# A change to a kernel

A Trainium2 kernel in Tile. Each change is traced through the code before it is run; then its result is given, and at the end why.

## The inputs

From the reference program:

~~~python
D_MODEL = 1024
BATCH = 1
SEQ = 2048
DEPTH = 2
N_A_LAYERS = DEPTH // 2
N_B_LAYERS = DEPTH - N_A_LAYERS
LRU_WIDTH = D_MODEL * 3 // 2
LRU_BLOCKS = 16
LRU_BLOCK_W = LRU_WIDTH // LRU_BLOCKS
CONV_WIDTH = 4
LRU_C = 8.0
N_Q_HEADS = 16
N_KV_HEADS = 2
GROUP = N_Q_HEADS // N_KV_HEADS
HEAD_DIM = 64
ATT_WIDTH = N_Q_HEADS * HEAD_DIM
WINDOW = 128
BLOCK = 128
EPS = 1e-6
kernel_name = "yoco_rglru_swa_sink_alibi_trunk"
_drawn_inputs = setup_inputs
def setup_inputs(seed: int = 0) -> dict:
    key = jax.random.key(seed)
    ks = jax.random.split(key, 20)
    nA, nB, R, D = N_A_LAYERS, N_B_LAYERS, LRU_WIDTH, D_MODEL
    f32 = jnp.float32
    nrm = lambda k, shape, s: jax.random.normal(k, shape, f32) * s
    x = jax.random.normal(ks[0], (BATCH, SEQ, D), f32)
    a_norm_g = 1.0 + nrm(ks[1], (nA, D), 0.02)
    a_w_in = nrm(ks[2], (nA, D, 2 * R), D ** -0.5)
    a_conv_w = nrm(ks[3], (nA, CONV_WIDTH, R), CONV_WIDTH ** -0.5)
    a_conv_b = nrm(ks[4], (nA, R), 0.01)
    a_gate_r_w = nrm(ks[5], (nA, LRU_BLOCKS, LRU_BLOCK_W, LRU_BLOCK_W), LRU_BLOCK_W ** -0.5)
    a_gate_r_b = nrm(ks[6], (nA, R), 0.01)
    a_gate_i_w = nrm(ks[7], (nA, LRU_BLOCKS, LRU_BLOCK_W, LRU_BLOCK_W), LRU_BLOCK_W ** -0.5)
    a_gate_i_b = nrm(ks[8], (nA, R), 0.01)
    a8 = jax.random.uniform(ks[9], (nA, R), f32, 0.9, 0.999)
    a0 = a8 ** (1.0 / LRU_C)
    a_lambda = jnp.log(a0) - jnp.log1p(-a0)
    a_w_out = nrm(ks[10], (nA, R, D), R ** -0.5)
    kv_norm_g = 1.0 + nrm(ks[11], (D,), 0.02)
    w_kv = nrm(ks[12], (D, 2 * N_KV_HEADS * HEAD_DIM), D ** -0.5)
    k_norm_g = 1.0 + nrm(ks[13], (HEAD_DIM,), 0.02)
    b_norm_g = 1.0 + nrm(ks[14], (nB, D), 0.02)
    b_w_in = nrm(ks[15], (nB, D, 2 * ATT_WIDTH), D ** -0.5)
    q_norm_g = 1.0 + nrm(ks[16], (nB, HEAD_DIM), 0.02)
    sinks = nrm(ks[17], (nB, N_Q_HEADS), 0.5)
    b_w_out = nrm(ks[18], (nB, ATT_WIDTH, D), ATT_WIDTH ** -0.5)
    return {"x": x, "a_norm_g": a_norm_g, "a_w_in": a_w_in, "a_conv_w": a_conv_w,
            "a_conv_b": a_conv_b, "a_gate_r_w": a_gate_r_w, "a_gate_r_b": a_gate_r_b,
            "a_gate_i_w": a_gate_i_w, "a_gate_i_b": a_gate_i_b, "a_lambda": a_lambda,
            "a_w_out": a_w_out, "kv_norm_g": kv_norm_g, "w_kv": w_kv, "k_norm_g": k_norm_g,
            "b_norm_g": b_norm_g, "b_w_in": b_w_in, "q_norm_g": q_norm_g, "sinks": sinks,
            "b_w_out": b_w_out}
def setup_inputs(seed=0):
    import zlib
    import numpy as np
    out = dict(_drawn_inputs(seed))
    spreads = {}
    factors = {'a_norm_g': 5.232,
     'a_gate_r_b': 8.0,
     'a_gate_i_b': 8.0,
     'kv_norm_g': 8.0,
     'k_norm_g': 8.0,
     'b_norm_g': 8.0,
     'q_norm_g': 8.0,
     'sinks': 64.0}
    for name, (base, spread) in spreads.items():
        noise = np.random.default_rng([zlib.crc32(name.encode()), seed]).standard_normal(out[name].shape)
        drawn = base * np.exp(spread * noise) if base else spread * noise
        out[name] = __import__('jax').numpy.asarray(drawn.astype(out[name].dtype))
    for name, factor in factors.items():
        out[name] = (out[name] * factor).astype(out[name].dtype)
    return out
~~~

## The kernel

This version passes the check below. Parts that the changes do not touch are left out, as marked.

~~~python
import itertools
import math
from contextlib import ExitStack
import numpy as np
import concourse.bass as bass
import concourse.tile as tile
from concourse import mybir
from concourse.masks import make_identity
from concourse._compat import with_exitstack
F32 = mybir.dt.float32
F16 = mybir.dt.float16
BF16 = mybir.dt.bfloat16
I32 = mybir.dt.int32
U32 = mybir.dt.uint32
AF = mybir.ActivationFunctionType
ALU = mybir.AluOpType
AX = mybir.AxisListType
P = 128
S = 2048
D = 1024
R = 1536
NB = S // P
KD = D // P
KR = R // P
CH = 512
NCH = S // CH
NTRI = 4
HEADS = 16
HD = 64
EPS = 1e-6
# ... lines 31 to 42 stand in the diff
FIRST = ((0, 1), (1, 2), (2, 4))
OUT_PLANNED = 2
WEIGHT = 30
TABLE = 0
WO_NS = 1200
RANKA = (2, 6, 6, 4, 5, 6, 2, 3, 4, 4, 6, 6)
FIRST_RANK = (3, 3, 2, 4, 5, 6, 5)
X_RING = (0, 1, 4)
HL_RING = (2, 3, 5)
LN2_15 = 15.0 * math.log(2.0)
ACT_, DVE_, POOL_, SP_, PE_ = range(5)
WAKE = 60
class Flag:
    def __init__(self, plan):
        self.plan, self.t, self.queue = plan, None, []
    def set(self):
        self.t = self.plan.now
        for chain, rank in self.queue:
            self.plan.step(chain, rank, self.t)
class Plan:
    def __init__(self, direct=False, weight=0, table_cost=1280):
        self.now = 0.0
        self.free = [0.0] * 5
        self.port = [0.0] * 5
        self.dma = 0.0
        self.direct = direct
        self.weight = weight
        self.table_cost = table_cost
        self.table = None
        self.asks = []
        self.n = 0
    def go(self, chain, rank):
        self.step(chain, rank, self.now + WAKE)
    def step(self, chain, rank, t, e=None):
        now, self.now = self.now, t
        r = next(chain, None)
        while r is not None and not isinstance(r, Flag) and r[0] is None:
            self.n += 1
            self.asks.append((t + r[1], rank, self.n, chain, (None, 0)))
            self.now = now
            return
        if isinstance(r, Flag):
            if r.t is None:
                r.queue.append((chain, rank))
            else:
                self.n += 1
                self.asks.append((max(t, r.t), rank, self.n, chain, (None, 0)))
        elif r is not None:
            self.n += 1
            if e == r[0] and self.direct:
                t = self.free[e]
            self.asks.append((t, rank, self.n, chain, r))
        self.now = now
# ... lines 96 to 112 left out
    def run(self, streams, slack=0):
        heads = [next(s, None) for s in streams]
        while True:
            pe = self.free[PE_]
            best = None
            for i, h in enumerate(heads):
# ... lines 119 to 125 left out
            if ask is None or best is not None and best[0] < self.begin(ask) + (ask[4][0] != PE_):
                t, i = best
                self.free[PE_] = t + heads[i][1]
                self.now = self.free[PE_] + (170 if heads[i][1] else 0)
                heads[i] = next(streams[i], None)
# ... lines 131 to 143 left out
        assert all(h is None for h in heads), "the plan is stuck"
@with_exitstack
def trunk(ctx, tc, x, wA, gw, par, gains, woA, wkv, wB, woB, vec, alib, out):
# ... lines 147 to 158 left out
    id16 = cp.tile([P, P], F16, name="id16")
# ... lines 160 to 164 left out
    mhalf = cp.tile([P, HEADS], F32, name="mhalf")
# ... lines 166 to 173 left out
    def pst(shape, dt, tag, name, bufs):
        return psum[0].tile(shape, dt, tag=tag, name=name, bufs=bufs)
    cnt = [0]
    def uniq(s):
        cnt[0] += 1
        return f"{s}_{cnt[0]}"
    def f2_turn(mx, n):
        tp = pst([n, P], F32, "tp", uniq("f2t"), 2)
        pe.transpose(tp, mx, id32)
        return tp
    def f2_round(tp, n):
        m1 = xp.tile([n, 1], F32, tag="f2m", name=uniq("f2m"), bufs=2)
        dve.tensor_reduce(m1, tp, AX.X, ALU.max)
        m2 = xp.tile([n, 1], F32, tag="f2n", name=uniq("f2n"), bufs=2)
        dve.tensor_scalar(m2, m1, 1e-30, None, ALU.max)
        m3 = xp.tile([n, 1], F32, tag="f2o", name=uniq("f2o"), bufs=2)
        dve.tensor_scalar(m3.bitcast(U32), m2.bitcast(U32), 0x7F800000, None, ALU.bitwise_and)
        dg = xp.tile([n, n], F32, tag="f2d", name=uniq("f2d"), bufs=2)
        dve.tensor_scalar(dg, id32[:n, :n], m3, None, ALU.mult)
        return dg
    def f2_back(dg, n):
        bp = pst([P, n], F32, "tp", uniq("f2b"), 2)
        pe.matmul(bp, ones[:n, :], dg, start=True, stop=True)
        return bp
    def floor2_apart(mx, n, keep, t1, t2):
        for _ in range(t1):
            yield 1
        with tc.issue_after(lastmm[0].ins):
            tp = f2_turn(mx, n)
        yield 1
        dg = f2_round(tp, n)
# ... lines 205 to 220 left out
    def col(name, n=1):
        return tmp[0].tile([P, n], F32, tag=f"{name}{n}", name=uniq(name), bufs=2)
    def mm(o, lhsT, rhs, start, stop):
        lastmm[0] = pe.matmul(o, lhsT, rhs, start=start, stop=stop, skip_group_check=True)
# ... lines 225 to 227 left out
    def wtile(name):
        return wp.tile([P, 2, 3072], F16, tag="W", name=name, bufs=4)
# ... lines 230 to 238 left out
    def split_flat(src, scale, hi, lo):
        act.activation(hi, src, AF.Copy, scale=scale)
        dve.scalar_tensor_tensor(lo, src, scale, hi, ALU.mult, ALU.subtract)
# ... lines 242 to 267 left out
    xnT = [(xk if c > 1 else xp).tile([P, 2 * KD * CH], F16, name=f"xnT{c}") for c in range(NCH)]
# ... lines 269 to 273 left out
    py, sy, cA = (xp.tile([P, NCH], F32, name=n) for n in ("py", "sy", "cA"))
    plan = Plan(True, WEIGHT, TABLE)
    flag = lambda: Flag(plan)
    rings = {}
    BUFS = dict(W=4, st=3, mm=6, tp=2, u=3, xc=4, hl=4, b3=2, gs=4, ri0=4, ri1=4, q=3, h=2, gw=2, f2=1)
    def take(tag):
        r = rings.setdefault(tag, [])
        f = None
        while len(r) >= BUFS[tag] and r[-BUFS[tag]] is not f:
            f = r[-BUFS[tag]]
            yield f
        r.append(flag())
# ... lines 286 to 288 left out
        plan.dma = t
        return t - plan.now
    def take_p1(tag, shape, dt=F32):
        f = yield from take(tag)
        return f, p1.tile(shape, dt, tag=tag, name=uniq(tag), bufs=BUFS[tag])
    class Fetch:
        def __init__(self, shape, src, rank):
            self.landed = flag()
            plan.go(self.steps(shape, src), rank)
        def steps(self, shape, src):
            self.free = yield from take("st")
            yield SP_, 450
            self.t = p1.tile(shape, F32, tag="st", name=uniq("st"), bufs=BUFS["st"])
            nc.sync.dma_start(self.t, src)
            yield None, landing(P * shape[-1] * (shape[1] if len(shape) > 2 else 1) / 256)
# ... lines 304 to 308 left out
    def floor2_steps(mx, n, keep, slack=300):
        lock = yield from take("f2")
        free = yield from take("tp")
# ... lines 312 to 314 left out
        tp = f2_turn(mx, n)
        yield DVE_, 700
        dg = f2_round(tp, n)
        free.set()
        free = yield from take("tp")
# ... lines 320 to 334 left out
    def split_lo(src, scale, hi, lo, done, ns):
        yield DVE_, ns, 1
        dve.scalar_tensor_tensor(lo, src, scale, hi, ALU.mult, ALU.subtract)
# ... lines 338 to 343 left out
    def split_part_steps(part, W, st, pw, rank):
# ... lines 345 to 349 left out
        w = wtile(uniq("w")).rearrange("p a (k c) -> p a k c", k=KD)
# ... lines 351 to 359 left out
    def split_gates_steps(W, load, pw, rank):
# ... lines 361 to 366 left out
        W["freeg"], w = yield from take_p1("gw", [P, 2, 2, GCOLS], F16)
# ... lines 368 to 376 left out
    def scales_x(g, W):
# ... lines 378 to 390 left out
        cw = xp.tile([P, 3, 5], F32, tag="cwS", name=uniq("cwS"), bufs=2)
# ... lines 392 to 446 left out
    def mm_slot():
        r = rings.setdefault("mm", [])
        f = None
        while len(r) >= BUFS["mm"] and r[-BUFS["mm"]] is not f:
            f = r[-BUFS["mm"]]
            yield [f], 0
        r.append(flag())
        return r[-1]
    def proj(W, part, j, c, name):
        free = yield from mm_slot()
        o = pst([P, CH], F32, "mm", uniq(name), BUFS["mm"])
        w = W["w%d" % part]
        n = 0
        for wi, xi in PASSES:
            f = W["lo%d" % part] if wi else W["hi%d" % part]
            for k0 in range(0, KD, 4):
                yield f[k0 : k0 + 4], 864
                for k in range(k0, k0 + 4):
                    mm(o, w[:, wi, k, j * P : (j + 1) * P], xnV[c][:, xi, k, :], n == 0, n == 3 * KD - 1)
                    n += 1
        return o, free
    def proj_first(W):
        fr = []
        for _ in range(3):
            f = yield from mm_slot()
            fr.append(f)
        o = [pst([P, CH], F32, "mm", uniq("pu"), BUFS["mm"]) for _ in range(3)]
        w = W["w0"]
        for i, (b0, b1) in enumerate(FIRST):
            cs = slice(b0 * P, b1 * P)
            d = max(65, (b1 - b0) * P / 2.4)
            for n, (wi, xi) in enumerate(PASSES):
                for k in range(KD):
                    need = [(x_lo if xi else x_hi)[b] for b in range(b0, b1)] + [W["lo0" if wi else "hi0"][k]]
                    yield need, 3 * d
                    for j in range(3):
                        mm(
# ... lines 484 to 518 left out
    class Unit:
        def __init__(self, u):
# ... lines 521 to 525 left out
            self.xf, self.hf, self.gf, self.qf = ({} for _ in range(4))
# ... lines 527 to 537 left out
    def inx(un, j, o, free):
# ... lines 539 to 544 left out
        act.copy(u[:, 3:], o)
# ... lines 546 to 566 left out
        un.hf[j], hl = yield from take_p1("hl", [P, 2, CH], F16)
        yield ACT_, 620
        act.copy(hl[:, 0], xc)
# ... lines 570 to 573 left out
        (pool if j in LO_POOL else dve).tensor_tensor(hl[:, 1], xc, hl[:, 0], ALU.subtract)
        un.hls[j] = hl
        if un.b3 is None:
            un.b3 = 0
            un.b3f, un.b3 = yield from take_p1("b3", [P, 2, CH], F16)
        while not hasattr(un, "b3f"):
            yield None, 100
        yield SP_, 100
        r = slice(32 * j, 32 * j + 32)
# ... lines 583 to 585 left out
    def gates(un):
# ... lines 587 to 589 left out
        for w in range(2):
            fr, o = [], []
            for j in range(3):
                f = yield from mm_slot()
                fr.append(f)
                o.append(pst([P, CH], F32, "mm", uniq("pr"), BUFS["mm"]))
                yield [], 648
                for n, (wi, xi) in enumerate(PASSES):
                    mm(o[j], gt[:, wi, w, j * P : (j + 1) * P], hls[j][:, xi], n == 0, False)
            yield [], 670
            for n, (wi, xi) in enumerate(PASSES):
                for j in range(3):
                    r = slice(32 * j, 32 * j + 32)
                    mm(o[j][r], gt[0:96, wi, w, 384 + 32 * j : 416 + 32 * j], b3[0:96, xi], False, n == 2)
# ... lines 604 to 610 left out
    def tables(un):
# ... lines 612 to 633 left out
        for j in range(3):
            un.qf[j], q = yield from take_p1("q", [P, CH])
# ... lines 636 to 660 left out
    def recur(un, j):
# ... lines 662 to 669 left out
        un.qf[j].set()
# ... lines 671 to 709 left out
        landed, free = flag(), flag()
# ... lines 711 to 735 left out
    def first_norm(b):
        xb = xb0[b]
        yield x0_f[b]
        f0, hi = yield from take_p1("ri0", [P, D], F16)
        f1, lo = yield from take_p1("ri1", [P, D], F16)
# ... lines 741 to 745 left out
        dve.scalar_tensor_tensor(lo, xb, r10, hi, ALU.mult, ALU.subtract)
        x0free[b].set()
        plan.go(first_turn(b, 1, lo, f1), FIRST_RANK[2])
    def first_turn(b, w, src, fl):
        free = yield from take("tp")
        tp = pst([P, KD, P], F16, "tp", uniq("xt"), BUFS["tp"])
        yield PE_, 620
        for k in range(KD):
            pe.transpose(tp[:, k], src[:, k * P : (k + 1) * P], id16)
        dest = xnV[0][:, w, :, b * P : (b + 1) * P]
        if w == 0:
            yield ACT_, 1000
            act.copy(dest, tp)
        else:
            yield DVE_, 690
            dve.tensor_copy(dest, tp)
# ... lines 762 to 764 left out
    def norm_steps(xb, lo):
        yield ACT_, 1250
        ss = xp.tile([P, 1], F32, tag="nss", name=uniq("ss"), bufs=4)
        act.activation(lo.bitcast(BF16), xb, AF.Square, accum_out=ss)
        yield POOL_, 190, 1
        var = xp.tile([P, 1], F32, tag="nvar", name=uniq("var"), bufs=4)
        pool.tensor_scalar(var, ss, 1.0 / D, EPS, ALU.mult, ALU.add)
        yield POOL_, 575
        rs = xp.tile([P, 1], F32, tag="nrs", name=uniq("rs"), bufs=4)
        pool.tensor_tensor(rs, var, mhalf[:, 0:1], ALU.pow)
        yield POOL_, 220, 1
        r10 = xp.tile([P, 1], F32, tag="nr10", name=uniq("r10"), bufs=4)
# ... lines 777 to 860 left out
    def norm_chain():
        for p in range(NB - 4):
# ... lines 863 to 870 left out
            xb, t = xb0[X_RING[p % 3]], xb0[HL_RING[p % 3]].bitcast(F16)
# ... lines 872 to 876 left out
            dve.scalar_tensor_tensor(lo, xb, r10, hi, ALU.mult, ALU.subtract)
# ... lines 878 to 897 left out
    def w_out():
# ... lines 899 to 902 left out
        for k, ld in enumerate(wo_loads(rank)):
# ... lines 904 to 916 left out
        for k, ld in enumerate(wo_loads(rank)):
            if k % 3 == 0:
                yield from take("W")
                wo.append(wtile(uniq("wo")).rearrange("p a (k c) -> p a k c", k=3))
# ... lines 921 to 950 left out
    def out_parts(b):
# ... lines 952 to 964 left out
        dve.scalar_tensor_tensor(yh[1], yb, sc, yh[0], ALU.mult, ALU.subtract)
        yparts_f[b].set()
    def out_products(b):
        yb, xb, yh = out_views(b)
        o, fr = [], []
        for lo, hi in ((0, 9), (9, KR)):
            for n in range(2):
                if lo == 0:
                    f = yield from mm_slot()
                    fr.append(f)
                    o.append(pst([P, CH], F32, "mm", uniq("po"), BUFS["mm"]))
                for t in range(lo, hi):
                    yield [yparts_f[b], wo_f[t]], 648
                    for yi, wi in PASSES:
                        mm(
# ... lines 980 to 985 left out
        left = [2]
        for n in range(2):
            plan.go(out_add(b, n, o[n], fr[n], xb, left), RANKA[11])
    def out_add(b, n, o, free, xb, left):
# ... lines 990 to 993 left out
        left[0] -= 1
        if left[0] == 0:
# ... lines 996 to 1000 left out
    plan.go(first_weights([Fetch([P, 4, 384], wsrc(0, 0, h), 0) for h in range(2)]), FIRST_RANK[0])
# ... lines 1002 to 1017 left out
    wq = [bw.tile([P, 2, 2, 2 * D], F16, name=f"wq{i}") for i in range(4)]
    wk = bw.tile([P, 2, KD, 256], F16, name="wk")
    vecs = bw.tile([P, 144], F32, name="vecs")
    xT = [bw.tile([P, 2 * KD, P], F16, name=f"xT{i}") for i in range(2)]
    nc.sync.dma_start(vecs, vec)
    pBs = bw.tile([P, 4], F32, name="pBs")
    pB = {k: pBs[:, i : i + 1] for i, k in enumerate(("kv", "q", "g", "o"))}
    swb = bw.tile([P, 1], F32, name="swb")
    def out_block(b):
# ... lines 1027 to 1030 left out
        o = [pst([P, CH], F32, "mm", uniq("po"), 6) for _ in range(2)]
        for lo, hi in ((0, 9), (9, KR)):
            for n in range(2):
                i = 0
                for t in range(lo, hi):
                    for yi, wi in PASSES:
                        mm(
# ... lines 1038 to 1048 left out
    def ahead(loads, n):
        q, loads = [], list(loads)
        for _ in range(len(loads)):
            while len(q) <= n and loads:
                q.append(loads.pop(0)())
# ... lines 1054 to 1070 left out
    def prep_B():
# ... lines 1072 to 1074 left out
        for i, st in enumerate(ahead(kv_loads + wB_loads + woB_loads, 3)):
# ... lines 1076 to 1084 left out
        tiles = ahead(kv_loads + wB_loads, 3)
# ... lines 1086 to 1097 left out
            dve.tensor_scalar(gsb[h], gain[:, 2 * KD :], inv[:, h + 1 : h + 2], 16384.0, ALU.mult, ALU.mult)
        for i in range(2 + 2 * KD):
            if i:
                st = next(tiles)
            if i < 2:
                for j in range(4):
                    k = 4 * i + j
                    split_flat(st[:, j], gsk[:, k : k + 1], wk[:, 0, k], wk[:, 1, k])
            else:
                k, h = (i - 2) // 2, i % 2
                v = wq[k // 2][:, :, k % 2, h * D : (h + 1) * D]
                split_flat(st, gsb[h][:, k : k + 1], v[:, 0], v[:, 1])
            yield 1
    wspool = ExitStack()
    ws = wspool.enter_context(tc.tile_pool(name="ws", bufs=1))
    def orow(wi, k):
        i = 2 * (k % 4) + wi
        return xnT[2 + k // 4][:, i * D : (i + 1) * D]
    def ws_load(k):
        st = ws.tile([P, D], F32, tag="ws", name=uniq("ws"), bufs=2)
        nc.sync.dma_start(st, woB[k * P : (k + 1) * P, :])
        return st
    def prep_out():
        for k, st in enumerate(ahead([lambda k=k: ws_load(k) for k in range(KD)], 1)):
            yield 1
            split_flat(st, swb, orow(0, k), orow(1, k))
            yield 1
    def y_scales(c0, c1):
        n = c1 - c0
        ym = col("ym", n)
        dve.tensor_reduce(ym, ymx[:, c0:c1], AX.X, ALU.max)
        yield from floor2_apart(ym, n, py[:, c0:c1], 4, 6)
        iy = col("iy", n)
        dve.reciprocal(iy, py[:, c0:c1])
        dve.tensor_scalar(sy[:, c0:c1], iy, 16384.0, None, ALU.mult)
        dve.tensor_scalar(cA[:, c0:c1], py[:, c0:c1], pwo, 2.0**-28, ALU.mult, ALU.mult)
    side = itertools.chain(y_scales(2, NCH), prep_B(), prep_out())
    for b in range(OUT_PLANNED, NB):
        for _ in out_block(b):
            run_side(side, 2, LATE5)
        if b == NB - 3:
            drain(side)
            fx = ws.tile([P, D], F32, tag="ws", name="fx", bufs=2)
            nc.sync.dma_start(fx, x1D[0])
            fh = ws.tile([P, D], F32, tag="ws", name="fh", bufs=2).bitcast(F16)
            normalize(fx, fh[:, 0:D], fh[:, D : 2 * D])
            flip(fh, xT[0])
    wspool.close()
    xpool.close()
    psA.close()
    psum[0] = ctx.enter_context(tc.tile_pool(name="psB", bufs=1, space=bass.MemoryType.PSUM, reuse_waits="tile"))
    p3 = ctx.enter_context(tc.tile_pool(name="p3", bufs=1, reuse_waits="tile"))
    tmp[0] = p3
# ... lines 1151 to 1157 stand in the diff
    ph1 = p3.tile([P, 2 * D], F16, name="ph1")
    phS = [t.rearrange("p (w h n) -> p w h n", w=2, h=8) for t in (wC_[:, 4 * D : 6 * D], ph1)]
    xhl = ppx[:, 0 : 2 * D]
    pTs = [ppx[:, 2 * n * D : 2 * (n + 1) * D].rearrange("p (w h n) -> p w h n", w=2, h=8) for n in (1, 2)]
    gg = p3.tile([P, HD], F32, name="gg")
    dve.scalar_tensor_tensor(gg, vecs[:, 0:64], 0.125, vecs[:, 64:128], ALU.mult, ALU.mult)
    ggm = p3.tile([P, 1], F32, name="ggm")
    dve.tensor_reduce(ggm, gg, AX.X, ALU.max, apply_absolute_value=True)
    dve.tensor_scalar(ggm, ggm, 2.0**-20, None, ALU.max)
    pgg = p3.tile([P, 1], F32, name="pgg")
    dve.tensor_scalar(pgg.bitcast(U32), ggm.bitcast(U32), 0x7F800000, None, ALU.bitwise_and)
    igg = p3.tile([P, 1], F32, name="igg")
    dve.reciprocal(igg, pgg)
    gk = p3.tile([P, HD], F32, name="gk")
    dve.tensor_scalar(gk, gg, igg, 2048.0, ALU.mult, ALU.mult)
    qsc = p3.tile([P, HEADS], F32, name="qsc")
    ssc = p3.tile([P, HEADS], F32, name="ssc")
    for h in range(0, HEADS, 2):
        pool.memset(qsc[:, h : h + 2], 2.0 ** (4 + h // 2))
        pool.memset(ssc[:, h : h + 2], 2.0 ** -(15 + h // 2))
    dve.tensor_scalar(ssc, ssc, pgg, None, ALU.mult)
    iss = p3.tile([P, 1], F32, name="iss")
    dve.tensor_scalar(iss, igg, 2.0**15, None, ALU.mult)
    al = p3.tile([P, 2 * P], F32, name="al")
    nc.sync.dma_start(al, alib)
    dve.tensor_scalar(al, al, iss, None, ALU.mult)
    negt = p3.tile([P, P], F32, name="negt")
    pool.affine_select(negt, ones, [[1, P]], ALU.is_gt, 0.0, base=0, channel_multiplier=-1)
    mask = p3.tile([P, P], I32, name="mask")
    dve.tensor_copy(mask, negt)
    dve.tensor_scalar(negt, negt, NEG, None, ALU.mult)
    def eps_of(key, name):
        i = p3.tile([P, 1], F32, name=name + "i")
        dve.reciprocal(i, pB[key])
        e = p3.tile([P, 1], F32, name=name)
        dve.tensor_scalar(i, i, 2.0**24, None, ALU.mult)
        dve.tensor_tensor(e, i, i, ALU.mult)
        dve.tensor_scalar(e, e, EPS, None, ALU.mult)
        return e
    epsk = eps_of("kv", "epsk")
    epsq = eps_of("q", "epsq")
    gscB = p3.tile([P, 1], F32, name="gscB")
    dve.tensor_scalar(gscB, pB["g"], 2.0**-24, None, ALU.mult)
    cB = p3.tile([P, 1], F32, name="cB")
    dve.tensor_scalar(cB, pB["o"], pB["kv"], 2.0**-31, ALU.mult, ALU.mult)
    st = [dict() for _ in range(NB)]
    bsf = lambda n: slice(8 * n, 8 * n + 8)
    flag = lambda: Flag(plan)
    plan = Plan()
    F = {k: [flag() for _ in range(NB)] for k in ("x1", "xT", "kT", "vt", "qT", "gs", "yT", "yfree", "yh", "q", "proj", "out")}
    H = {k: [flag() for _ in range(2 * NB)] for k in ("s", "cut", "pT", "pU", "sums", "gsr", "pv")}
    ring = {"mm": [], "s": [], "po": []}
    def slot(kind, bufs):
        r = ring[kind]
        return [r[-bufs]] if len(r) >= bufs else []
    def taken(kind):
        ring[kind].append(flag())
        return ring[kind][-1]
    def proj3(o, xt, w, n0, n1, nk=KD):
        d = 4 * (n1 - n0) / 2.4
        i = 0
        for xi, wi in PASSES:
            for k in range(nk):
                if i and i % 4 == 0:
                    yield [], d
# ... lines 1223 to 1230 stand in the diff
    def qrow(wi, k):
        return wq[k // 2][:, wi, k % 2, :]
    def kvrow(wi, k):
        return wk[:, wi, k, :]
    def project(b):
        xt = xT[b % 2]
        yield from product([F["xT"][b]], [P, 256], xt, kvrow, 0, 256, KD, lambda o, f: plan.go(kv_chain(b, o, f), RANK[3]))
        st[b]["qparts"] = [flag() for _ in range(2)]
        for n in range(2):
            yield from product(
                [], [P, CH], xt, qrow, n * CH, n * CH + CH, KD, lambda o, f, n=n: plan.go(q_part(b, n, o, f), RANK[4])
            )
        plan.go(q_chain(b), RANK[5])
    def project_gate(b):
        xt = xT[b % 2]
        st[b]["gs"] = gsS[b % 2]
        st[b]["gparts"] = [flag() for _ in range(2)]
        for n in range(2):
            yield from product(
                [],
                [P, CH],
                xt,
                qrow,
                D + n * CH,
                D + n * CH + CH,
                KD,
                lambda o, f, n=n: plan.go(g_part(b, n, o, f), RANK[6]),
            )
        F["proj"][b].set()
    def finish(b):
        d = st[b]
        parts = d["parts"]
        nk = KD // parts
        for p in range(parts):
            for n in range(2):
                yt = d["yTt"][:, 2 * p * nk : 2 * (p + 1) * nk]
                yield from product(
                    [],
                    [P, CH],
                    yt,
                    lambda wi, k: orow(wi, p * nk + k),
                    n * CH,
                    n * CH + CH,
                    nk,
                    lambda o, f, n=n, p=p: plan.go(x_add(b, n, p, o, f), RANK[7]),
                )
            if p + 1 < parts:
                yield [d["yTp"]], 0
        F["out"][b].set()
    def scores(b, n):
        d = st[b]
        yield [F["qT"][b], F["kT"][b]], 0
        if n == 0:
            for k in ("rl", "lsum", "mr", "mt", "bi", "sk"):
# ... lines 1285 to 1303 stand in the diff
        d = st[b]
        i = 2 * b + n
        yield [F["vt"][b], H["pT"][i]], 0
        plan.go(scale_gate(b, n), RANK[1])
        vt = d["vt"]
        for q4 in range(2):
            for k, p in enumerate((pTs[n], phS[n])):
                yield (slot("po", 2) if k == 0 else [H["pU"][i]]), 300
                if k == 0:
                    o = pst([P, 4, 2, HD], F32, "po", uniq("po"), 2)
                    free = taken("po")
                for w in range(2):
                    for j in range(4):
                        h = 4 * q4 + j
                        of = o[:, j, 0] if w else o[:, j].rearrange("p a d -> p (a d)")
                        v = vt[:, k, n, 0] if w else vt[:, k, n].rearrange("p a d -> p (a d)")
                        mm(of, p[:, w, h], v, k + w + j == 0, k == 1 and w == 1)
            plan.go(y_part(b, n, q4, o, free), RANK[2])
            if q4 == 0:
                yield GAPS[1]
        H["pv"][i].set()
    def attention():
        for b in range(NB):
            g = TIMES[min(b, 1) if b < NB - 2 else b - NB + 4]
            steps = [scores(b, 0), scores(b, 1), values(b, 0)]
            if b:
                steps.insert(1 if b < NB - 1 else 2, values(b - 1, 1))
            for step, more in zip(steps, g):
                yield from step
                yield more
        yield from values(NB - 1, 1)
    def others():
        seq = [("project", 0), ("gate", 0)]
        for b in range(NB):
            if b + 1 < NB:
                seq += [("project", b + 1), ("gate", b + 1)]
            if b:
                seq.append(("finish", b - 1))
        for i, late in reversed(list(enumerate(LATER))):
            j = seq.index(("finish", NB - 1 - len(LATER) + i))
            seq.insert(j + late, seq.pop(j))
        for kind, b in seq + [("finish", NB - 1)]:
            if kind == "finish":
                yield [F["yT"][b]], 0
            yield from {"project": project, "gate": project_gate, "finish": finish}[kind](b)
    passed, due = [0.0, False], []
    def first_stream():
        target = 0.0
        for item in itertools.chain([LEAD], attention()):
            if isinstance(item, tuple):
                yield item
                continue
            target += item
            if not passed[1] and passed[0] < target:
                due.append((target, flag()))
                yield [due[-1][1]], 0
    def second_stream():
        for head in others():
            yield head
            passed[0] += head[1]
            while due and due[0][0] <= passed[0]:
                due.pop(0)[1].set()
        passed[1] = True
        for _, f in due:
            f.set()
    LANDS = {"turn": (2450, 2350), "keys": (1250, 1150), "block": (2900, 1600)}
    queue = [0.0]
    def landing(kind):
        least, rate = LANDS[kind]
        queue[0] = max(plan.now + least, queue[0] + rate)
# ... lines 1374 to 1384 stand in the diff
            pe.transpose(tp[:, i], src[:, i * P : (i + 1) * P], id16)
        if engine == DVE_:
            yield DVE_, 60 + 80 * n
            dve.tensor_copy(dest, tp[:, 0:n])
        else:
            yield ACT_, 200 + 100 * n
            act.copy(dest, tp[:, 0:n])
        free.set()
        done.set()
    def fetch_chain(b):
        if b >= 4:
            yield st[b - 4]["stored"]
        yield SP_, 300
        xb = p3.tile([P, D], F32, tag="x1", name=uniq("x1"), bufs=4)
        nc.sync.dma_start(xb, x1D[b])
        st[b]["x1"] = xb
        yield None, landing("block")
        F["x1"][b].set()
    def norm_chain():
        for b in range(1, NB):
            yield F["x1"][b]
            xb = st[b]["x1"]
            hi, lo = xhl[:, 0:D], xhl[:, D : 2 * D]
            yield ACT_, 1250
            ss = col("ss")
            act.activation(lo.bitcast(BF16), xb, AF.Square, accum_out=ss)
            yield DVE_, 160, 1
            var = col("var")
            dve.tensor_scalar(var, ss, 1.0 / D, EPS, ALU.mult, ALU.add)
            yield POOL_, 560
            rs = col("rs")
            pool.tensor_tensor(rs, var, mhalf[:, 0:1], ALU.pow)
            yield DVE_, 160, 1
            r10 = col("r10")
            dve.tensor_scalar(r10, rs, 1024.0, None, ALU.mult)
            yield ACT_, 1150
            act.activation(hi, xb, AF.Copy, scale=r10)
            yield DVE_, 1280, 1
            dve.scalar_tensor_tensor(lo, xb, r10, hi, ALU.mult, ALU.subtract)
            if b >= 2:
                yield F["proj"][b - 2]
            yield SP_, 2000
            flip(xhl, xT[b % 2])
            yield None, 2600
            F["xT"][b].set()
    def kv_chain(b, kv, free):
        d = st[b]
        yield ACT_, 650
        kn = p3.tile([P, 2, HD], F32, tag="kn", name=uniq("kn"), bufs=1)
        kss = col("kss", 2)
        for h in range(2):
            act.activation(kn[:, h], kv[:, h * 64 : h * 64 + 64], AF.Square, accum_out=kss[:, h : h + 1])
        yield DVE_, 230, 1
        kva = col("kva", 2)
        dve.tensor_scalar(kva, kss, 1.0 / HD, epsk, ALU.mult, ALU.add)
        yield POOL_, 720
        rk = col("rk", 2)
        pool.tensor_tensor(rk, kva, mhalf[:, 0:2], ALU.pow)
        yield DVE_, 500
        for h in range(2):
            dve.scalar_tensor_tensor(kn[:, h], kv[:, h * 64 : h * 64 + 64], rk[:, h : h + 1], gk, ALU.mult, ALU.mult)
        yield ACT_, 270
        v32 = p3.tile([P, 2, HD], F32, tag="v32", name=uniq("v32"), bufs=2)
        act.activation(v32, kv[:, 128:256].rearrange("p (h d) -> p h d", h=2), AF.Copy, scale=2.0**-21)
        d["v32"] = v32
        free.set()
        plan.go(v_chain(b), RANK[10])
        yield ACT_, 500
        kd = p3.tile([P, 2, 2, 2, HD], F16, tag="kd", name=uniq("kd"), bufs=1)
        for r in range(2):
            act.copy(kd[:, :, 0, r], kn)
        yield POOL_, 900, 1
        for r in range(2):
            pool.tensor_tensor(kd[:, :, 1, r], kn, kd[:, :, 0, 0], ALU.subtract)
        if b >= 2:
            yield H["s"][2 * b - 3]
        yield SP_, 1200
        kt = p3.tile([P, 2, 2, 2, P], F16, tag="kT", name=uniq("kT"), bufs=2)
        flip(kd.rearrange("p h w r d -> p (h w r d)"), kt.rearrange("p h w r n -> p (h w) r n")[:, :, 1, :])
        d["kT"] = kt
        yield None, landing("keys")
        yield POOL_, 620, 1
        if b == 0:
            pool.memset(kt[:, :, :, 0, :], 0.0)
        else:
            pool.tensor_copy(kt[:, :, :, 0, :], st[b - 1]["kT"][:, :, :, 1, :])
        F["kT"][b].set()
    def v_chain(b):
        d = st[b]
        v32 = d["v32"]
        if b >= 2:
            yield H["pv"][2 * b - 3]
        yield ACT_, 280
        vt = p3.tile([P, 2, 2, 2, HD], F16, tag="vt", name=uniq("vt"), bufs=2)
        act.copy(vt[:, 0, :, 0], v32)
        yield POOL_, 880, 1
        vd = p3.tile([P, 2, HD], F32, tag="vd", name=uniq("vd"), bufs=1)
        pool.tensor_tensor(vt[:, 0, :, 1], v32, vt[:, 0, :, 0], ALU.subtract)
        if b == 0:
            pool.tensor_scalar(vd, v32, -1.0, None, ALU.mult)
        else:
            pool.tensor_tensor(vd, st[b - 1]["v32"], v32, ALU.subtract)
        yield ACT_, 290
        act.copy(vt[:, 1, :, 0], vd)
        yield POOL_, 430, 1
        pool.tensor_tensor(vt[:, 1, :, 1], vd, vt[:, 1, :, 0], ALU.subtract)
        d["vt"] = vt
        F["vt"][b].set()
# ... lines 1493 to 1499 stand in the diff
        act.copy(sl, o)
        free.set()
        st[b]["qparts"][n].set()
    def q_chain(b):
# ... lines 1504 to 1511 stand in the diff
        yield DVE_, 230, 1
        qva = col("qva", HEADS)
        dve.tensor_scalar(qva, qss, 1.0 / HD, epsq, ALU.mult, ALU.add)
        yield POOL_, 2920
        rq = col("rq", HEADS)
        pool.tensor_tensor(rq, qva, mhalf, ALU.pow)
        yield POOL_, 220, 1
        rq2 = col("rq2", HEADS)
        pool.tensor_tensor(rq2, rq, qsc, ALU.mult)
# ... lines 1521 to 1535 stand in the diff
            for i, e in enumerate((ACT_, DVE_)):
                plan.go(turn(qf[:, i * D : (i + 1) * D], qT[:, KD * i : KD * (i + 1)], KD, e, fs[i]), RANK[5])
            yield fs[0]
            yield fs[1]
            F["q"][b].set()
        else:
            flip(qf, qT)
            F["q"][b].set()
            yield None, landing("turn")
        F["qT"][b].set()
    def g_part(b, n, o, free):
        if b >= 2:
            yield F["yfree"][b - 2]
        yield ACT_, 690, 0, "silu"
        act.activation(st[b]["gs"][:, n * CH : n * CH + CH], o, AF.Silu, scale=gscB)
        free.set()
        st[b]["gparts"][n].set()
    def evacuate(b, n, hp, o, free, left):
        s, d = sS, st[b]
        sl = s[:, 2 * hp : 2 * hp + 2]
        if b:
            yield H["cut"][2 * b + n - 2]
        yield ACT_, 350
        act.copy(sl, o[:, :, P:])
        yield DVE_, 440
        dve.copy_predicated(sl, mask.unsqueeze(1).to_broadcast([P, 2, P]), o[:, :, 0:P])
        free.set()
        if b == 0:
            yield DVE_, 330, 1
            dve.tensor_tensor(sl, sl, negt.unsqueeze(1).to_broadcast([P, 2, P]), ALU.add)
        yield DVE_, 440, 1
        for i in range(2):
            h = 2 * hp + i
            m = d["mr"][:, h : h + 1]
            dve.tensor_tensor_reduce(s[:, h], s[:, h], al[:, i * P : (i + 1) * P], 1.0, -3.4e38, ALU.add, ALU.max, m)
        left[0] -= 1
        if left[0] == 0:
            plan.go(softmax(b, n), RANK[11])
    def softmax(b, n):
        s, d = sS, st[b]
        hs, i = bsf(n), 2 * b + n
        mr, mt, bi, sk, lsum, rl = (d[k][:, hs] for k in ("mr", "mt", "bi", "sk", "lsum", "rl"))
        vec = vecs[:, 128 + 8 * n : 136 + 8 * n]
        yield DVE_, 500, 1
        dve.tensor_tensor(mt, mr, ssc[:, hs], ALU.mult)
        dve.tensor_tensor(mt, mt, vec, ALU.max)
        dve.tensor_scalar(bi, mt, -1.0, LN2_15, ALU.mult, ALU.add)
        for h in range(8 * n, 8 * n + 8):
            yield ACT_, 480, 0, "exp"
            act.activation(
                s[:, h],
                s[:, h],
                AF.Exp,
                bias=d["bi"][:, h : h + 1],
                scale=ssc[:, h : h + 1],
                accum_out=d["lsum"][:, h : h + 1],
            )
        plan.go(row_sums(b, n), RANK[12])
        ph, pT = phS[n], pTs[n]
        if b:
            yield H["pv"][i - 2]
        yield DVE_, 700, 1
        dve.tensor_copy(ph[:, 0], s[:, hs])
        fs = [flag() for _ in range(2)]
        if b in TURNED[1]:
            plan.go(turn(ph[:, 0].rearrange("p h n -> p (h n)"), pT[:, 0], KD, ACT_, fs[0]), RANK[11])
        yield DVE_, 1220, 1
        dve.tensor_tensor(ph[:, 1], s[:, hs], ph[:, 0], ALU.subtract)
        H["cut"][i].set()
        if b in TURNED[1]:
            plan.go(turn(ph[:, 1].rearrange("p h n -> p (h n)"), pT[:, 1], KD, DVE_, fs[1]), RANK[11])
            yield fs[0]
            yield fs[1]
        else:
            yield SP_, 1900
            flip(ph.rearrange("p w h n -> p (w h n)"), pT.rearrange("p w h n -> p (w h) n"))
            yield None, landing("turn")
        H["pT"][i].set()
        for w in range(2):
            yield POOL_, 1090, 1
            pool.affine_select(ph[:, w], pT[:, w], [[0, 8], [-1, P]], ALU.is_gt, 0.0, base=0, channel_multiplier=1)
        H["pU"][i].set()
    def row_sums(b, n):
        d = st[b]
        hs, i = bsf(n), 2 * b + n
        mr, mt, bi, sk, lsum, rl = (d[k][:, hs] for k in ("mr", "mt", "bi", "sk", "lsum", "rl"))
        vec = vecs[:, 128 + 8 * n : 136 + 8 * n]
        yield DVE_, 160, 1
        dve.tensor_tensor(sk, vec, bi, ALU.add)
# ... lines 1625 to 1639 left out
    def y_part(b, n, q4, o, free):
# ... lines 1641 to 1645 left out
        act.copy(yv, o[:, :, 1])
# ... lines 1647 to 1649 left out
        if q4 == 1 and (n == 1 or st[b]["parts"] == 2):
            plan.go(gate_chain(b, n if st[b]["parts"] == 2 else 0), RANK[13])
    def gate_chain(b, i):
# ... lines 1653 to 1672 left out
        co = p3.tile([P, 1], F32, tag="co", name=uniq("co"), bufs=4)
        dve.tensor_tensor(co, pyb, cB, ALU.mult)
        d.setdefault("co", []).append(co)
# ... lines 1676 to 1681 left out
        if b in TURNED[2] and i == 0:
            d["yTt"] = p3.tile([P, 2 * KD, P], F16, tag="yT", name=uniq("yT"), bufs=2)
# ... lines 1684 to 1687 left out
        if b in TURNED[2]:
            plan.go(turn(yh[:, 0:n], d["yTt"][:, i * m : i * m + m // 2], m // 2, ACT_, fs[0]), RANK[13])
        yield DVE_, 1285 / parts, 1
        dve.scalar_tensor_tensor(yh[:, n : 2 * n], yi, syb, yh[:, 0:n], ALU.mult, ALU.subtract)
        if i == parts - 1:
            F["yfree"][b].set()
        if b in TURNED[2]:
            plan.go(turn(yh[:, n : 2 * n], d["yTt"][:, i * m + m // 2 : (i + 1) * m], m // 2, DVE_, fs[1]), RANK[13])
# ... lines 1696 to 1698 left out
        else:
# ... lines 1700 to 1702 left out
            if i == 0:
                d["yTt"] = p3.tile([P, 2 * KD, P], F16, tag="yT", name=uniq("yT"), bufs=2)
# ... lines 1705 to 1709 left out
    def x_add(b, n, p, o, free):
        d = st[b]
        sl = d["x1"][:, n * CH : n * CH + CH]
        yield DVE_, 740
        dve.scalar_tensor_tensor(sl, o, d["co"][p], sl, ALU.mult, ALU.add)
        free.set()
        if d["parts"] == 2:
            if p == 1:
                yield SP_, 300
                nc.sync.dma_start(out[b * P : (b + 1) * P, n * CH : n * CH + CH], sl)
# ... lines 1720 to 1728 left out
    for b in range(NB):
        plan.go(fetch_chain(b), RANK[8])
    plan.go(norm_chain(), RANK[9])
# ... lines 1732 to 1734 left out
def _layout(inputs):
# ... lines 1736 to 1738 left out
    for g in range(NTRI):
        for i, w in enumerate((wr, wi)):
# ... lines 1741 to 1747 left out
    for g in range(NTRI):
        for j in range(3):
            m = iter(range(96 * (4 * g + j), 96 * (4 * g + j + 1)))
            for r in range(P):
                perm.append(96 * (4 * g + 3) + r if r // 32 == j else next(m))
# ... lines 1753 to 1763 left out
    slopes = np.exp2(-8.0 * np.arange(1, HEADS + 1, dtype=np.float32) / HEADS).astype(np.float32)
# ... lines 1765 to 1780 left out
def kernel(**inputs):
# ... lines 1782 to 1785 left out
    for name, a in _layout(inputs).items():
        a = np.ascontiguousarray(a)
        arrays[f"in_{name}_dram"] = a
        args.append(
            nc.dram_tensor(f"in_{name}_dram", a.shape, mybir.dt.from_np(a.dtype), kind="ExternalInput").ap()
        )
    for i, (shape, dtype) in enumerate(_OUTS):
        dt = mybir.dt.from_np(np.dtype(dtype))
        args.append(nc.dram_tensor(f"out_{i}_dram", shape, dt, kind="ExternalOutput").ap())
# ... lines 1795 to 1798 left out
~~~

## The check

Each version is built for the chip and then run in the instruction-level simulator with its race detector on. The run must end, and the outputs must be finite and agree with the reference within bounds. A version can fail by a data race, a semaphore race, a deadlock, NaN or inf, wrong values, a read of memory that it has not written, or a refusal by the build. The simulator fills memory that was never written with NaN and refuses most reads of bytes that still belong to an earlier tile. Tile gives a tile its slot at its first write; tiles of one tag take their slots in the order in which the code first writes them, while other ready work may be reordered; a deadlock over slots is found when the kernel is built.

## Change 1, to the kernel above

~~~diff
--- before.py
+++ after.py
@@ -31,12 +31,13 @@
 GCOLS = 480
 NEG = -3.0e38
 LEAD = 4247
-PAIR, GAPS = 440, (200, 0)
+PAIR, LOWS, GAPS = 220, 620, (150, 0)
 TIMES = ((2559, 5094, 34030, 39052), (1700, 8506, 3406, 7647), (33135, 3406, 20406, 28900), (0, 50171, 12765, 21253))
 LATER = (3, 0, 4)
 RANK = (4, 5, 3, 0, 2, 4, 0, 4, 3, 1, 5, 3, 5, 0)
 SLACK = 800
 TURNED = ((0,), (15,), (14, 15))
+MM_B, S_B = 2, 4
 LATE5 = 200
 LO_POOL = (1, 2)
 PREP_AT = (2, 1, 0, 3)
@@ -1151,7 +1152,8 @@
     wA_, wB_, wC_, ppx = (wtile(n).rearrange("p a b -> p (a b)") for n in ("sq", "qy", "gg", "ppx"))
     sS = wA_[:, 0 : 4 * D].bitcast(F32).rearrange("p (h n) -> p h n", h=HEADS)
     qnS = wA_[:, 4 * D : 6 * D].bitcast(F32).rearrange("p (h d) -> p h d", h=HEADS)
-    qhS = wB_[:, 0 : 2 * D].rearrange("p (h r d) -> p h r d", h=HEADS, r=2)
+    qhS = wB_[:, 0 : 2 * D].rearrange("p (h x d) -> p h x d", h=HEADS // 2, x=4)
+    qparts = (qhS[:, :, 0:4:3], qhS[:, :, 1:3])
     yS = wB_[:, 2 * D : 4 * D].bitcast(F32)
     yhl = wB_[:, 4 * D : 6 * D]
     gsS = [wC_[:, 2 * i * D : 2 * (i + 1) * D].bitcast(F32) for i in range(2)]
@@ -1223,8 +1225,8 @@
                 mm(o[0], xt[:, xi * nk + k, :], w(wi, k)[:, n0:n1], i == 0, i == 3 * nk - 1)
                 i += 1
     def product(need, shape, xt, w, n0, n1, nk, then):
-        yield need + slot("mm", 3), 4 * (n1 - n0) / 2.4
-        o = [pst(shape, F32, "mm", uniq("pm"), 3)]
+        yield need + slot("mm", MM_B), 4 * (n1 - n0) / 2.4
+        o = [pst(shape, F32, "mm", uniq("pm"), MM_B)]
         free = taken("mm")
         yield from proj3(o, xt, w, n0, n1, nk)
         then(o[0], free)
@@ -1285,19 +1287,27 @@
                 d[k] = col(k, HEADS)
             d["parts"] = 2 if b == NB - 1 else 1
         qT, kt = d["qT"], d["kT"]
-        left, free = [4], None
-        for hp in range(4 * n, 4 * n + 4):
-            while slot("s", 3) not in ([], [free]):
-                free = slot("s", 3)[0]
+        left, o, frees = [4], [], []
+        for hp in range(4):
+            free = None
+            while slot("s", S_B) not in ([], [free]):
+                free = slot("s", S_B)[0]
                 yield [free], 0
-            free = taken("s")
-            o = pst([P, 2, 2 * P], F32, "s", uniq("s"), 3)
+            frees.append(taken("s"))
+            o.append(pst([P, 2, 2 * P], F32, "s", uniq("s"), S_B))
+        yield [], LOWS
+        for a, c in ((0, 1), (2, 3), (1, 0), (3, 2)):
+            for i, hp in ((0, a), (1, c)):
+                h = 8 * n + 2 * hp + i
+                r = slice(64 * i, 64 * i + 64)
+                k = kt[r, h // 8, 1].rearrange("p r n -> p (r n)")
+                mm(o[hp][:, i], qT[r, h], k, (a, c) in ((0, 1), (2, 3)), False)
+        for hp in range(4):
             yield [], PAIR
             for i in range(2):
-                h = 2 * hp + i
-                for w in range(2):
-                    mm(o[:, i], qT[:, h], kt[:, h // 8, w].rearrange("p r n -> p (r n)"), w == 0, w == 1)
-            plan.go(evacuate(b, n, hp, o, free, left), RANK[0])
+                h = 8 * n + 2 * hp + i
+                mm(o[hp][:, i], qT[:, h], kt[:, h // 8, 0].rearrange("p r n -> p (r n)"), False, True)
+            plan.go(evacuate(b, n, 4 * n + hp, o[hp], frees[hp], left), RANK[0])
             yield GAPS[0]
         H["s"][2 * b + n].set()
     def values(b, n):
@@ -1374,11 +1384,11 @@
         return queue[0] - plan.now
     def turn(src, dest, n, engine, done):
         free = None
-        while slot("s", 3) not in ([], [free]):
-            free = slot("s", 3)[0]
+        while slot("s", S_B) not in ([], [free]):
+            free = slot("s", S_B)[0]
             yield free
         free = taken("s")
-        tp = pst([P, KD, P], F16, "s", uniq("tp"), 3)
+        tp = pst([P, KD, P], F16, "s", uniq("tp"), S_B)
         yield None, SLACK
         yield PE_, 64 * n
         for i in range(n):
@@ -1493,7 +1503,7 @@
     def q_part(b, n, o, free):
         if b:
             yield F["q"][b - 1]
-        sq = qhS.rearrange("p h r d -> p (h r d)").bitcast(F32)
+        sq = qhS.rearrange("p h x d -> p (h x d)").bitcast(F32)
         sl = qnS[:, 8 * n : 8 * n + 8].rearrange("p h d -> p (h d)")
         yield ACT_, 1170
         act.activation(sq[:, n * CH : n * CH + CH], o, AF.Square)
@@ -1504,8 +1514,9 @@
         d = st[b]
         yield d["qparts"][0]
         yield d["qparts"][1]
-        sq = qhS.rearrange("p h r d -> p (h r d)").bitcast(F32)
-        qn, qh = qnS, qhS
+        sq = qhS.rearrange("p h x d -> p (h x d)").bitcast(F32)
+        qn = qnS
+        qp = qn.rearrange("p (h i) d -> p h i d", i=2)
         yield DVE_, 1210
         qss = col("qss", HEADS)
         dve.tensor_reduce(qss, sq.rearrange("p (h d) -> p h d", d=HD), AX.X, ALU.add)
@@ -1521,15 +1532,15 @@
         yield POOL_, 1900, 1
         pool.tensor_tensor(qn, qn, rq2.unsqueeze(2).to_broadcast([P, HEADS, HD]), ALU.mult)
         yield ACT_, 1050
-        act.copy(qh[:, :, 0], qn)
+        act.copy(qparts[0], qp)
         yield DVE_, 1200, 1
-        dve.tensor_tensor(qh[:, :, 1], qn, qh[:, :, 0], ALU.subtract)
+        dve.tensor_tensor(qparts[1], qp, qparts[0], ALU.subtract)
         if b:
             yield H["s"][2 * b - 1]
         if b not in TURNED[0]:
             yield SP_, 1900
         qT = p3.tile([P, HEADS, P], F16, tag="qT", name=uniq("qT"), bufs=1)
-        qf = qh.rearrange("p h r d -> p (h r d)")
+        qf = qhS.rearrange("p h x d -> p (h x d)")
         d["qT"] = qT
         if b in TURNED[0]:
             fs = [flag() for _ in range(2)]
~~~

### Trace

1. The hunks in order.
- Constants: planning costs `PAIR`, `LOWS`, `GAPS`; new `MM_B, S_B = 2, 4`.
- `qhS`: the same 2·D fp16 columns of `wB_`, viewed as [P, 8 pairs, 4, 64]; `qparts` are the views x = {0,3} and x = {1,2}.
- `product`: PSUM tag "mm" goes from 3 slots to 2.
- `scores`: tag "s" goes from 3 slots to 4; four tiles are taken at once; new 64-row matmuls with `kt[r, .., 1]`; new start flags; `evacuate` gets `4 * n + hp`.
- `turn`: tag "s" with `S_B`.
- `q_part`, `q_chain`: `sq` view renamed; hi and lo are written through `qparts`; `qf` is built from `qhS`.

2. PSUM space in `psB`. "mm" tiles are at most [P, 512] fp32, one bank. An "s" tile is [P, 2, 256] fp32 = 2048 B, or [P, 8, 128] fp16 = 2048 B, one bank. A "po" tile is 4·2·64·4 = 2048 B. Before: 3 + 3 + 2 = 8. After: 2 + 4 + 2 = 8 banks, which fits.

3. Layout of q. `qp` is [P, 8, 2, 64], head 2p+i. `qparts[0]` puts hi of the even head at x=0 and hi of the odd head at x=3. `qparts[1]` puts lo of the even head at x=1 and lo of the odd head at x=2. Each 128-column block is transposed into `qT[:, h]`: even h has rows 0-63 hi and 64-127 lo; odd h has rows 0-63 lo and 64-127 hi. All four x positions are written before `qf` is read. The `0:4:3` view is an element step of 192 along the partition, which is legal. `sq` covers the same bytes as before and is reduced into `qss` before `act.copy(qparts[0], qp)`, which depends on it through `rq2` and `qn`.

4. Arithmetic of the scores. `kd[:, :, w, r]` duplicates each part over r, so `kt[:, g, w]` has the same 64 key rows in both partition halves. The new small matmul uses `r = slice(64*i, 64*i+64)`: i=0 takes rows 0-63 of an even head (hi), i=1 takes rows 64-127 of an odd head (hi). Both multiply k lo. Both operands start at the same partition, 0 or 64, as the tile position requires. The full matmul gives (hi+lo)·k hi in either order of halves. Only lo·lo is dropped, about 2^-22 relative. Head indices: n=1, hp=3, i=1 gives h=15, `h // 8` = 1; `evacuate` gets 7 and handles heads 14, 15, consistent with that.

5. Start flags, run by hand. Each `o[hp]` is one bank; half i is columns 256·i to 256·i+255; every output spans 128 partitions.
- (0,1): o0[:,0] start, rows 0-63; o1[:,1] start, rows 64-127.
- (2,3): o2[:,0] start; o3[:,1] start.
- (1,0): o1[:,0] no start; o0[:,1] no start.
- (3,2): o3[:,0] no start; o2[:,1] no start.
Does a non-start write land on stale sums? The Trainium skill, "PSUM — Partial Sum Buffer", states that a first matmul clears the written-bits of the whole bank over the quadrants it writes, and that a later matmul without the flag overwrites where the bit is clear. Each bank gets exactly one start, on its first write; the other half has disjoint columns with clear bits, so it overwrites. The full matmuls then add on set bits in both halves. No second start follows in the bank. The sums are right if the matmuls run in this order; they all write their tile, so Tile keeps them in queue order per tile, and TensorE starts and ends matmuls in program order.

6. Row tiles in one bank. The small matmuls have K=64, at row tiles 0 and 64. Bank o0 is written by row tile 0 (matmul 1) and row tile 64 (matmul 6). Bank o1 is written by row tile 64 (matmul 2) and row tile 0 (matmul 5). Likewise o2 (3, 8) and o3 (4, 7). The same skill page warns that different row tiles must not access one bank at the same time, that software has to synchronise them, and that such a collision raises an error or gives wrong sums. Tile gives two TensorE instructions on one tile queue order only, which does not cover different row tiles. Is anything else between them? `mm` is a bare `pe.matmul`; no semaphore or drain stands in the loop, and all eight are issued after one `yield [], LOWS`.

7. Does the interleave close it? In written order the row tiles alternate 0, 64, 0, 64, 0, 64, 0, 64 over banks o0, o1, o2, o3, o1, o0, o3, o2. Adjacent pairs on different row tiles always hit different banks. Matmul 5 (tile 0, o1) starts only after matmul 3 leaves tile 0, and ends are in program order, so matmul 2 has streamed by then. Matmul 7 (tile 0, o3) against matmul 4 (tile 64, o3) has 5 between on tile 0, the same pattern. So the separation rests on array occupancy and on the written order across tiles; no wait orders the two writes. Then the first full matmul on o0 follows matmul 8, and it uses all rows. The pair of cross-row-tile writes in one bank is unsynchronised in the sense of the rule, though spaced in time. Whether the builder or the race detector accepts the spacing is not visible in the printed lines.

8. Slots of "s". `scores` takes all four ring entries; each waits for the flag four places back. With b=0: `turn` takes two entries (q hi, lo), frees them after its copy, then `scores(0,0)` takes four, waiting on those two. `scores(0,1)` needs all four `evacuate` frees; `evacuate` waits only on `H["cut"][2b+n-2]`, set by an earlier softmax before its `turn` results are awaited. At b=15: `scores(15,1)` and the turns of `softmax(15,0)` share the ring. If `scores` has taken entries while a turn takes the next, the turn waits on a flag freed by an earlier or the current `scores`; `scores` waits only on entries older than its own. A turn entry placed between two `scores` entries could wait on an unstarted `scores` tile only if four entries lie between: two turns plus at most three scores entries, e.g. s0, t, t, s1, s2 puts s2 waiting on s0's free. That cycle is possible only if the turns enter after s0 is taken; `softmax(15,0)` starts after all its evacuations, by which time `scores(15,1)` has probably taken all four or is timed by `TIMES`. A possible stall, not a certain one.

9. "mm" with 2 slots: each `product` waits on the flag two back. `q_part` waits on `F["q"][b-1]` and `g_part` on `yfree[b-2]`, both fed by the other stream and earlier blocks. `finish` order is unchanged, so fewer slots only tighten the pacing.

10. Weighing. Space, layout and flags are sound. A plan stall in step 8 depends on timing. The main risk is step 6: each "s" bank receives writes from row tiles 0 and 64 with no wait, on every schedule, from `scores(0,0)` on. Against it stands the order `((0, 1), (2, 3), (1, 0), (3, 2))`, which puts a same-row-tile matmul between the two writes, so they cannot stream together. That line appears to close the access; the forecast is a narrow pass, with a bank conflict the first alternative.

Verdict before the run: it passes the check (chance of passing: 57 in 100).

### Result

The version failed with a data race.

~~~text
PsumBankConflict: PSUM bank conflict (core 0): PE WRITE(s_1013_7710) and the earlier PE WRITE(s_1013_7710) both use PSUM bank 3, partitions 0-31, and nothing orders them: the earlier instruction is PE instruction #8838 and engine PE is only synchronized with PE instructions through #8818. PSUM collision: two Tensor Engine matmuls from different row tiles (stationary operands at SBUF partitions 64 and 0, tiling mode 64x128) write the same PSUM bank quadrant (partitions 0-127 and 0-127) without ordering. The PE array runs different row tiles of one tiling mode concurrently; on trn2 this is NRT error 1004 (PSUM_COLLISION) at 4 or more fp32 columns per matmul and silently wrong sums at 1-2 columns.
Prior Instruction I-7714 :  PE Matmult out=[dt.float32@s_1013_7710_set+256:[[512, 128], [1, 256]]] in=[dt.float16@kT_987_7541_set+65792:[[1024, 64], [1, 256]], dt.float16@qT_999_7646_set+131456:[[2048, 64], [1, 128]]] start_tensor_calc=True stop_tensor_calc=False tile_size=(64, 128) tile_position=(64, 0) ldweights=False 
Current Instruction I-7717 :  PE Matmult out=[dt.float32@s_1013_7710_set:[[512, 128], [1, 256]]] in=[dt.float16@kT_987_7541_set+256:[[1024, 64], [1, 256]], dt.float16@qT_999_7646_set+256:[[2048, 64], [1, 128]]] start_tensor_calc=False stop_tensor_calc=False tile_size=(64, 128) tile_position=(0, 0) ldweights=False 
~~~

## Trying a fix

Step 6 found it. The message's tile `s_1013_7710` is `o[0]`: I-7714, at columns from 256 and tile_position (64, 0), is matmul 6; I-7717, at (0, 0), is the full-name head-0 row-tile-0 write that Tile emitted later. Queue order alone cannot separate them.

~~~diff
--- before.py
+++ after.py
@@ -1297,14 +1297,14 @@
             o.append(pst([P, 2, 2 * P], F32, "s", uniq("s"), S_B))
         yield [], LOWS
-        for a, c in ((0, 1), (2, 3), (1, 0), (3, 2)):
-            for i, hp in ((0, a), (1, c)):
-                h = 8 * n + 2 * hp + i
-                r = slice(64 * i, 64 * i + 64)
+        for i in range(2):
+            for hp in range(4):
+                h = 8 * n + 4 * (hp // 2) + hp % 2 + 2 * i
+                r = slice(64 * (hp % 2), 64 * (hp % 2) + 64)
                 k = kt[r, h // 8, 1].rearrange("p r n -> p (r n)")
-                mm(o[hp][:, i], qT[r, h], k, (a, c) in ((0, 1), (2, 3)), False)
+                mm(o[hp][:, i], qT[r, h], k, i == 0, False)
         for hp in range(4):
             yield [], PAIR
             for i in range(2):
-                h = 8 * n + 2 * hp + i
+                h = 8 * n + 4 * (hp // 2) + hp % 2 + 2 * i
                 mm(o[hp][:, i], qT[:, h], kt[:, h // 8, 0].rearrange("p r n -> p (r n)"), False, True)
             plan.go(evacuate(b, n, 4 * n + hp, o[hp], frees[hp], left), RANK[0])
@@ -1564,5 +1564,6 @@
     def evacuate(b, n, hp, o, free, left):
         s, d = sS, st[b]
-        sl = s[:, 2 * hp : 2 * hp + 2]
+        h0, odd = 4 * (hp // 2) + hp % 2, hp % 2
+        sl = s[:, h0 : h0 + 3 : 2]
         if b:
             yield H["cut"][2 * b + n - 2]
@@ -1577,7 +1578,7 @@
         yield DVE_, 440, 1
         for i in range(2):
-            h = 2 * hp + i
+            h = h0 + 2 * i
             m = d["mr"][:, h : h + 1]
-            dve.tensor_tensor_reduce(s[:, h], s[:, h], al[:, i * P : (i + 1) * P], 1.0, -3.4e38, ALU.add, ALU.max, m)
+            dve.tensor_tensor_reduce(s[:, h], s[:, h], al[:, odd * P : (odd + 1) * P], 1.0, -3.4e38, ALU.add, ALU.max, m)
         left[0] -= 1
         if left[0] == 0:
~~~

Each "s" bank now holds two heads of one parity, so its 64-row matmuls all use one row tile, while neighbours still alternate tiles 0 and 64 on different banks. Each bank keeps one start. `evacuate` follows with heads `h0` and `h0 + 2` and one alibi half; the slots stay 8 banks. The risks are the strided `sl` in `copy_predicated` and a conflict between the 64-row and the 128-row mode. Earlier code already mixes tiling modes, so a pass is likely. Chance of passing: 84 in 100.

The patched version passed the check.

The pass confirms that one row tile per bank satisfies the check; it was not run on a chip. The patch cures the fault, keeping tiles 0 and 64 alternating and giving up only adjacent heads sharing a bank. The cause named the wrong pair. "is `o[0]`": `qT` offsets select heads 3 and 2, so `o[1]`. "is matmul 6": I-7714 has start set, matmul 2. "full-name head-0 row-tile-0 write": I-7717 is head 2's small matmul 5.

## Why change 1 failed

The rule comes from the Trainium skill, "PSUM — Partial Sum Buffer": different row tiles must not access one bank at the same time, and software has to synchronise them. The check counts no matmul issued in between as ordering. Before the change nothing here could break the rule, because the score matmuls used all 128 rows.

On a chip such a collision gives error 1004 at 256 columns, but whether these two matmuls overlap with matmuls 3 and 4 between them is not run.

The trace in hindsight. Step 6 found the fault and named the pair: "Bank o1 is written by row tile 64 (matmul 2) and row tile 0 (matmul 5)". Step 10 then let it go. Step 7 argued "so matmul 2 has streamed by then", and step 10 concluded "so they cannot stream together. That line appears to close the access". Step 7 left open whether the check accepts such spacing; step 10 took array occupancy and program order for the synchronisation that the rule demands. Step 7 had itself written "no wait orders the two writes", and the check fails accesses that nothing orders. The bare `pe.matmul` in `mm` and the single `yield [], LOWS` before all eight matmuls showed this.

Step 8's "only if four entries lie between" is miscounted: in its example s0, t, t, s1, s2 four entries precede s2, with three between; a single turn after s0 would make s3 wait on s0 in the same way. Its "(q hi, lo)" is also wrong: `qf[:, i * D : (i + 1) * D]` gives each of the two turns eight heads, with hi and lo together. The stall it raised did not stop the build, and the patched version keeps the same four-slot take.

To carry over. When a change splits matmuls into row tiles, list for each PSUM bank and 32-partition quadrant the start partitions of the operands of every writer. Two row tiles of one tiling mode that write the same quadrant of a bank need a wait or an explicit drain between them, or separate banks. Matmuls of that mode into other banks, like matmuls 3 and 4 here, do not count as ordering for the check.
